# Clearing of the second forget-gate attention tile set: one whole-region GpSimd memset, with the constant rows written on VectorE

A Trainium2 kernel in raw Bass, reviewed for correctness before it was run.

## The reference

~~~python
import jax, jax.numpy as jnp
from jax import lax
import numpy as np
D_MODEL = 1024
BATCH = 1
SEQ = 512
DEPTH = 1
MEM_LEN = 256
FOX_HEADS = 8
FOX_HEAD_DIM = 64
DSA_HEADS = 8
DSA_HEAD_DIM = 64
IDX_HEADS = 8
IDX_DIM = 64
MEM_HEADS = 4
MEM_HEAD_DIM = 128
BRANCH_WIDTH = 512
N_BRANCHES = 3
D_FF = 2816
ROPE_THETA = 10000.0
Q_BLOCK = 128
TOPK_MAX = 256
EPS = 1e-6
SPLIT_SIZES = (
    BRANCH_WIDTH, BRANCH_WIDTH, BRANCH_WIDTH,
    FOX_HEADS,
    BRANCH_WIDTH, DSA_HEAD_DIM, DSA_HEAD_DIM,
    IDX_HEADS * IDX_DIM, IDX_DIM, IDX_HEADS,
    BRANCH_WIDTH,
    N_BRANCHES * D_MODEL,
)
SPLIT_POINTS = tuple(int(v) for v in np.cumsum(SPLIT_SIZES)[:-1])
D_IN = int(sum(SPLIT_SIZES))
def rmsnorm(x, g):
    xf = x.astype(jnp.float32)
    y = xf * lax.rsqrt(jnp.mean(xf * xf, axis=-1, keepdims=True) + EPS)
    return (y * g.astype(jnp.float32)).astype(x.dtype)
def swiglu(x, w_gate, w_up, w_down):
    return (jax.nn.silu(x @ w_gate) * (x @ w_up)) @ w_down
def rope_tables(positions, dim, dtype):
    inv_freq = ROPE_THETA ** (-jnp.arange(0, dim, 2, dtype=jnp.float32) / dim)
    ang = positions.astype(jnp.float32)[..., None] * inv_freq
    return jnp.cos(ang)[:, :, None, :].astype(dtype), jnp.sin(ang)[:, :, None, :].astype(dtype)
def rope(x, cos, sin):
    x1, x2 = jnp.split(x, 2, axis=-1)
    return jnp.concatenate([x1 * cos - x2 * sin, x2 * cos + x1 * sin], axis=-1)
def to_blocks(a):
    B, S = a.shape[:2]
    return a.reshape((B, S // Q_BLOCK, Q_BLOCK) + a.shape[2:]).swapaxes(0, 1)
def from_blocks(a):
    nb, B, Q = a.shape[:3]
    return a.swapaxes(0, 1).reshape((B, nb * Q) + a.shape[3:])
def fox_attention(q, k, v, logf):
    B, S, H, hd = q.shape
    c = jnp.cumsum(logf, axis=1)
    c_keys = c.transpose(0, 2, 1)
    key_pos = jnp.arange(S)
    scale = hd ** -0.5
    def block(args):
        qi, ci, bi = args
        qpos = bi * Q_BLOCK + jnp.arange(Q_BLOCK)
        s = jnp.einsum('bqhd,bkhd->bhqk', qi, k).astype(jnp.float32) * scale
        s = s + ci.transpose(0, 2, 1)[..., None] - c_keys[:, :, None, :]
        s = jnp.where(key_pos[None, :] <= qpos[:, None], s, -jnp.inf)
        p = jax.nn.softmax(s, axis=-1)
        return jnp.einsum('bhqk,bkhd->bqhd', p.astype(v.dtype), v)
    out = lax.map(block, (to_blocks(q), to_blocks(c), jnp.arange(S // Q_BLOCK)))
    return from_blocks(out).reshape(B, S, H * hd)
def dsa_attention(q, k, v, iq, ik, iw, k_sel):
    B, S, H, hd = q.shape
    key_pos = jnp.arange(S)
    scale = hd ** -0.5
    gather = jax.vmap(lambda a, i: a[i])
    def block(args):
        qi, iqi, iwi, bi = args
        qpos = bi * Q_BLOCK + jnp.arange(Q_BLOCK)
        sc = jnp.einsum('bqhd,bkd->bqhk', iqi, ik).astype(jnp.float32)
        score = jnp.einsum('bqh,bqhk->bqk', iwi.astype(jnp.float32), jax.nn.relu(sc))
        score = jnp.where((key_pos[None, :] <= qpos[:, None])[None], score, -jnp.inf)
        _, idx = lax.top_k(score, k_sel)
        valid = idx <= qpos[None, :, None]
        ks = gather(k, idx)
        vs = gather(v, idx)
        s = jnp.einsum('bqhd,bqkd->bqhk', qi, ks).astype(jnp.float32) * scale
        s = jnp.where(valid[:, :, None, :], s, -jnp.inf)
        p = jax.nn.softmax(s, axis=-1)
        return jnp.einsum('bqhk,bqkd->bqhd', p.astype(vs.dtype), vs)
    out = lax.map(block, (to_blocks(q), to_blocks(iq), to_blocks(iw), jnp.arange(S // Q_BLOCK)))
    return from_blocks(out).reshape(B, S, H * hd)
def memory_attention(q, km, vm):
    B, S, H, hd = q.shape
    s = jnp.einsum('bshd,bmhd->bhsm', q, km).astype(jnp.float32) * hd ** -0.5
    p = jax.nn.softmax(s, axis=-1)
    return jnp.einsum('bhsm,bmhd->bshd', p.astype(vm.dtype), vm).reshape(B, S, H * hd)
def first_inputs(seed: int = 0) -> dict:
    key = jax.random.key(seed)
    ks = jax.random.split(key, 24)
    f32 = jnp.float32
    def w(k, shape, fan_in):
        return jax.random.normal(k, shape, f32) * fan_in ** -0.5
    def gain(k, shape):
        return 1.0 + 0.02 * jax.random.normal(k, shape, f32)
    L = DEPTH
    return {
        "x": jax.random.normal(ks[0], (BATCH, SEQ, D_MODEL), f32),
        "mem": jax.random.normal(ks[1], (BATCH, MEM_LEN, D_MODEL), f32),
        "positions": jnp.broadcast_to(jnp.arange(SEQ, dtype=jnp.int32), (BATCH, SEQ)),
        "ffn1_norm": gain(ks[2], (L, D_MODEL)),
        "ffn1_w_gate": w(ks[3], (L, D_MODEL, D_FF), D_MODEL),
        "ffn1_w_up": w(ks[4], (L, D_MODEL, D_FF), D_MODEL),
        "ffn1_w_down": w(ks[5], (L, D_FF, D_MODEL), D_FF),
        "mix_norm": gain(ks[6], (L, D_MODEL)),
        "mem_norm": gain(ks[7], (L, D_MODEL)),
        "w_in": w(ks[8], (L, D_MODEL, D_IN), D_MODEL),
        "b_forget": 3.0 + 0.5 * jax.random.normal(ks[9], (L, FOX_HEADS), f32),
        "fox_q_norm": gain(ks[10], (L, FOX_HEAD_DIM)),
        "fox_k_norm": gain(ks[11], (L, FOX_HEAD_DIM)),
        "dsa_q_norm": gain(ks[12], (L, DSA_HEAD_DIM)),
        "dsa_k_norm": gain(ks[13], (L, DSA_HEAD_DIM)),
        "mem_q_norm": gain(ks[14], (L, MEM_HEAD_DIM)),
        "mem_k_norm": gain(ks[15], (L, MEM_HEAD_DIM)),
        "w_mem_kv": w(ks[16], (L, D_MODEL, 2 * BRANCH_WIDTH), D_MODEL),
        "w_branch": w(ks[17], (L, N_BRANCHES, BRANCH_WIDTH, D_MODEL), BRANCH_WIDTH),
        "w_out": w(ks[18], (L, D_MODEL, D_MODEL), D_MODEL),
        "ffn2_norm": gain(ks[19], (L, D_MODEL)),
        "ffn2_w_gate": w(ks[20], (L, D_MODEL, D_FF), D_MODEL),
        "ffn2_w_up": w(ks[21], (L, D_MODEL, D_FF), D_MODEL),
        "ffn2_w_down": w(ks[22], (L, D_FF, D_MODEL), D_FF),
    }
def first_block(x, mem, positions, ffn1_norm, ffn1_w_gate, ffn1_w_up, ffn1_w_down, mix_norm,
              mem_norm, w_in, b_forget, fox_q_norm, fox_k_norm, dsa_q_norm, dsa_k_norm,
              mem_q_norm, mem_k_norm, w_mem_kv, w_branch, w_out, ffn2_norm, ffn2_w_gate,
              ffn2_w_up, ffn2_w_down):
    B, S, D = x.shape
    M = mem.shape[1]
    k_sel = min(TOPK_MAX, S // 4)
    cos, sin = rope_tables(positions, DSA_HEAD_DIM, x.dtype)
    cos_i, sin_i = rope_tables(positions, IDX_DIM, x.dtype)
    h = x
    for l in range(DEPTH):
        h = h + 0.5 * swiglu(rmsnorm(h, ffn1_norm[l]), ffn1_w_gate[l], ffn1_w_up[l], ffn1_w_down[l])
        u = rmsnorm(h, mix_norm[l])
        (fq, fk, fv, ff, dq, dk, dv, iq, ik, iw, mq, g) = jnp.split(u @ w_in[l], SPLIT_POINTS, axis=-1)
        fq = rmsnorm(fq.reshape(B, S, FOX_HEADS, FOX_HEAD_DIM), fox_q_norm[l])
        fk = rmsnorm(fk.reshape(B, S, FOX_HEADS, FOX_HEAD_DIM), fox_k_norm[l])
        fv = fv.reshape(B, S, FOX_HEADS, FOX_HEAD_DIM)
        logf = jax.nn.log_sigmoid(ff.astype(jnp.float32) + b_forget[l].astype(jnp.float32))
        o_a = fox_attention(fq, fk, fv, logf)
        dq = rope(rmsnorm(dq.reshape(B, S, DSA_HEADS, DSA_HEAD_DIM), dsa_q_norm[l]), cos, sin)
        dk = rope(rmsnorm(dk[:, :, None, :], dsa_k_norm[l]), cos, sin)[:, :, 0, :]
        iq = rope(iq.reshape(B, S, IDX_HEADS, IDX_DIM), cos_i, sin_i)
        ik = rope(ik[:, :, None, :], cos_i, sin_i)[:, :, 0, :]
        iw = iw * (IDX_HEADS ** -0.5 * IDX_DIM ** -0.5)
        o_b = dsa_attention(dq, dk, dv, iq, ik, iw, k_sel)
        km, vm = jnp.split(rmsnorm(mem, mem_norm[l]) @ w_mem_kv[l], 2, axis=-1)
        km = rmsnorm(km.reshape(B, M, MEM_HEADS, MEM_HEAD_DIM), mem_k_norm[l])
        vm = vm.reshape(B, M, MEM_HEADS, MEM_HEAD_DIM)
        mq = rmsnorm(mq.reshape(B, S, MEM_HEADS, MEM_HEAD_DIM), mem_q_norm[l])
        o_c = memory_attention(mq, km, vm)
        branches = jnp.stack([o_a, o_b, o_c], axis=2)
        proj = jnp.einsum('bsnw,nwd->bsnd', branches, w_branch[l])
        gates = jax.nn.sigmoid(g.reshape(B, S, N_BRANCHES, D))
        h = h + jnp.sum(gates * proj, axis=2) @ w_out[l]
        h = h + 0.5 * swiglu(rmsnorm(h, ffn2_norm[l]), ffn2_w_gate[l], ffn2_w_up[l], ffn2_w_down[l])
    return h
HEAD_DIM = 64
N_HEADS_A = 8
N_KV_A = 2
N_HEADS_B = 8
N_KV_B = 2
WIDTH_A = N_HEADS_A * HEAD_DIM
WIDTH_B = N_HEADS_B * HEAD_DIM
MIX_WIDTH = WIDTH_A + WIDTH_B
WINDOW = 128
GRID_W = 64
D_FF_2 = ((8 * D_MODEL + 3 * 256 - 1) // (3 * 256)) * 256
IN_COLS = (N_HEADS_A + 2 * N_KV_A + N_HEADS_B + 2 * N_KV_B) * HEAD_DIM
SPLITS = tuple(int(s) for s in np.cumsum([WIDTH_A, N_KV_A * HEAD_DIM, N_KV_A * HEAD_DIM,
                                           WIDTH_B, N_KV_B * HEAD_DIM])[:])
def rms_norm(x, g):
    xf = x.astype(jnp.float32)
    y = xf * lax.rsqrt(jnp.mean(xf * xf, axis=-1, keepdims=True) + EPS)
    return (y * g.astype(jnp.float32)).astype(x.dtype)
def apply_rope(x, ang):
    cos = jnp.cos(ang)[None, :, None, :].astype(x.dtype)
    sin = jnp.sin(ang)[None, :, None, :].astype(x.dtype)
    x1, x2 = jnp.split(x, 2, axis=-1)
    return jnp.concatenate([x1 * cos - x2 * sin, x2 * cos + x1 * sin], axis=-1)
def global_attention(q, k, v):
    B, S, Hq, D = q.shape
    Hkv = k.shape[2]
    G = Hq // Hkv
    nb = S // Q_BLOCK
    qb = q.reshape(B, nb, Q_BLOCK, Hkv, G, D).transpose(1, 0, 2, 3, 4, 5)
    scale = D ** -0.5
    def one_block(qi):
        s = jnp.einsum('bqkgd,bskd->bkgqs', qi, k).astype(jnp.float32) * scale
        p = jax.nn.softmax(s, axis=-1).astype(v.dtype)
        return jnp.einsum('bkgqs,bskd->bqkgd', p, v)
    o = lax.map(one_block, qb)
    return o.transpose(1, 0, 2, 3, 4, 5).reshape(B, S, Hq * D)
def window_attention(q, k, v, sink):
    B, S, Hq, D = q.shape
    Hkv = k.shape[2]
    G = Hq // Hkv
    nb = S // Q_BLOCK
    C = 3 * Q_BLOCK
    qb = q.reshape(B, nb, Q_BLOCK, Hkv, G, D)
    pad = ((0, 0), (Q_BLOCK, Q_BLOCK), (0, 0), (0, 0))
    kp = jnp.pad(k, pad).reshape(B, nb + 2, Q_BLOCK, Hkv, D)
    vp = jnp.pad(v, pad).reshape(B, nb + 2, Q_BLOCK, Hkv, D)
    kb = jnp.concatenate([kp[:, :-2], kp[:, 1:-1], kp[:, 2:]], axis=2)
    vb = jnp.concatenate([vp[:, :-2], vp[:, 1:-1], vp[:, 2:]], axis=2)
    scale = D ** -0.5
    s = jnp.einsum('bnqkgd,bnckd->bnkgqc', qb, kb).astype(jnp.float32) * scale
    blk = jnp.arange(nb)[:, None, None]
    qpos = blk * Q_BLOCK + jnp.arange(Q_BLOCK)[None, :, None]
    kpos = (blk - 1) * Q_BLOCK + jnp.arange(C)[None, None, :]
    valid = (jnp.abs(kpos - qpos) <= WINDOW) & (kpos >= 0) & (kpos < S)
    s = jnp.where(valid[None, :, None, None], s, -jnp.inf)
    sink_l = sink.astype(jnp.float32).reshape(1, 1, Hkv, G, 1, 1)
    m = jnp.maximum(jnp.max(s, axis=-1, keepdims=True), sink_l)
    e = jnp.exp(s - m)
    den = jnp.sum(e, axis=-1, keepdims=True) + jnp.exp(sink_l - m)
    p = (e / den).astype(v.dtype)
    o = jnp.einsum('bnkgqc,bnckd->bnqkgd', p, vb)
    return o.reshape(B, S, Hq * D)
def second_inputs(seed: int = 0) -> dict:
    key = jax.random.key(seed)
    ks = jax.random.split(key, 16)
    f32 = jnp.float32
    def gain(k, n):
        return 1.0 + 0.05 * jax.random.normal(k, (DEPTH, n), f32)
    def dense(k, fan_in, fan_out):
        return jax.random.normal(k, (DEPTH, fan_in, fan_out), f32) * fan_in ** -0.5
    return {
        "x": jax.random.normal(ks[0], (BATCH, SEQ, D_MODEL), f32),
        "norm_mix_pre": gain(ks[1], D_MODEL),
        "w_in": dense(ks[2], D_MODEL, IN_COLS),
        "q_norm_a": gain(ks[3], HEAD_DIM),
        "k_norm_a": gain(ks[4], HEAD_DIM),
        "sink_b": 0.5 * jax.random.normal(ks[5], (DEPTH, N_HEADS_B), f32),
        "group_norm_a": gain(ks[6], WIDTH_A),
        "group_norm_b": gain(ks[7], WIDTH_B),
        "w_out": dense(ks[8], MIX_WIDTH, D_MODEL),
        "norm_mix_post": gain(ks[9], D_MODEL),
        "norm_ffn_pre": gain(ks[10], D_MODEL),
        "w_gate": dense(ks[11], D_MODEL, D_FF_2),
        "w_up": dense(ks[12], D_MODEL, D_FF_2),
        "w_down": dense(ks[13], D_FF_2, D_MODEL),
        "norm_ffn_post": gain(ks[14], D_MODEL),
    }
def second_block(x, norm_mix_pre, w_in, q_norm_a, k_norm_a, sink_b, group_norm_a, group_norm_b,
              w_out, norm_mix_post, norm_ffn_pre, w_gate, w_up, w_down, norm_ffn_post):
    B, S, _ = x.shape
    rows = S // GRID_W
    t = jnp.arange(S, dtype=jnp.float32)
    row = jnp.broadcast_to(jnp.arange(rows, dtype=jnp.float32)[:, None], (rows, GRID_W)).reshape(S)
    col = jnp.broadcast_to(jnp.arange(GRID_W, dtype=jnp.float32)[None, :], (rows, GRID_W)).reshape(S)
    ax_pairs = HEAD_DIM // 4
    freq_ax = ROPE_THETA ** (-jnp.arange(ax_pairs, dtype=jnp.float32) / ax_pairs)
    ang_axial = jnp.concatenate([row[:, None] * freq_ax[None, :], col[:, None] * freq_ax[None, :]], axis=-1)
    n_pairs = HEAD_DIM // 2
    freq_1d = ROPE_THETA ** (-jnp.arange(n_pairs, dtype=jnp.float32) / n_pairs)
    ang_1d = t[:, None] * freq_1d[None, :]
    for l in range(DEPTH):
        h = rms_norm(x, norm_mix_pre[l])
        proj = h @ w_in[l]
        qa, ka, va, qb, kb, vb = jnp.split(proj, SPLITS, axis=-1)
        qa = apply_rope(rms_norm(qa.reshape(B, S, N_HEADS_A, HEAD_DIM), q_norm_a[l]), ang_axial)
        ka = apply_rope(rms_norm(ka.reshape(B, S, N_KV_A, HEAD_DIM), k_norm_a[l]), ang_axial)
        va = va.reshape(B, S, N_KV_A, HEAD_DIM)
        out_a = global_attention(qa, ka, va)
        qb = apply_rope(qb.reshape(B, S, N_HEADS_B, HEAD_DIM), ang_1d)
        kb = apply_rope(kb.reshape(B, S, N_KV_B, HEAD_DIM), ang_1d)
        vb = vb.reshape(B, S, N_KV_B, HEAD_DIM)
        out_b = window_attention(qb, kb, vb, sink_b[l])
        mixed = jnp.concatenate([rms_norm(out_a, group_norm_a[l]),
                                 rms_norm(out_b, group_norm_b[l])], axis=-1) @ w_out[l]
        x = x + rms_norm(mixed, norm_mix_post[l])
        h = rms_norm(x, norm_ffn_pre[l])
        f = (jax.nn.silu(h @ w_gate[l]) * (h @ w_up[l])) @ w_down[l]
        x = x + rms_norm(f, norm_ffn_post[l])
    return x
def setup_inputs(seed=0):
    out = dict(first_inputs(seed))
    for name, value in second_inputs(seed + 1).items():
        if name != "x":
            out[name + "_2"] = value
    return out
def reference(
    x, mem, positions, ffn1_norm, ffn1_w_gate, ffn1_w_up, ffn1_w_down, mix_norm, mem_norm, w_in,
    b_forget, fox_q_norm, fox_k_norm, dsa_q_norm, dsa_k_norm, mem_q_norm, mem_k_norm, w_mem_kv,
    w_branch, w_out, ffn2_norm, ffn2_w_gate, ffn2_w_up, ffn2_w_down, norm_mix_pre_2, w_in_2,
    q_norm_a_2, k_norm_a_2, sink_b_2, group_norm_a_2, group_norm_b_2, w_out_2, norm_mix_post_2,
    norm_ffn_pre_2, w_gate_2, w_up_2, w_down_2, norm_ffn_post_2,
):
    x = first_block(
        x, mem, positions, ffn1_norm, ffn1_w_gate, ffn1_w_up, ffn1_w_down, mix_norm, mem_norm,
        w_in, b_forget, fox_q_norm, fox_k_norm, dsa_q_norm, dsa_k_norm, mem_q_norm, mem_k_norm,
        w_mem_kv, w_branch, w_out, ffn2_norm, ffn2_w_gate, ffn2_w_up, ffn2_w_down,
    )
    return second_block(
        x, norm_mix_pre_2, w_in_2, q_norm_a_2, k_norm_a_2, sink_b_2, group_norm_a_2,
        group_norm_b_2, w_out_2, norm_mix_post_2, norm_ffn_pre_2, w_gate_2, w_up_2, w_down_2,
        norm_ffn_post_2,
    )
_drawn_inputs = setup_inputs
def setup_inputs(seed=0):
    import zlib
    import numpy as np
    out = dict(_drawn_inputs(seed))
    spreads = {}
    factors = {'ffn1_norm': 3.6,
     'mix_norm': 3.261,
     'mem_norm': 8.0,
     'fox_q_norm': 8.0,
     'fox_k_norm': 8.0,
     'dsa_q_norm': 8.0,
     'dsa_k_norm': 8.0,
     'mem_q_norm': 8.0,
     'mem_k_norm': 8.0,
     'ffn2_norm': 5.041,
     'sink_b_2': 64.0,
     'norm_mix_pre_2': 7.77,
     'q_norm_a_2': 8.0,
     'k_norm_a_2': 8.0,
     'group_norm_a_2': 8.0,
     'group_norm_b_2': 8.0,
     'norm_mix_post_2': 8.0,
     'norm_ffn_pre_2': 8.0,
     'norm_ffn_post_2': 8.0}
    for name, (base, spread) in spreads.items():
        noise = np.random.default_rng([zlib.crc32(name.encode()), seed]).standard_normal(out[name].shape)
        drawn = base * np.exp(spread * noise) if base else spread * noise
        out[name] = __import__('jax').numpy.asarray(drawn.astype(out[name].dtype))
    for name, factor in factors.items():
        out[name] = (out[name] * factor).astype(out[name].dtype)
    return out
~~~

## The kernel before

This version failed with a data race:

~~~text
RaceCondition: Serialization hazard (Pool instruction with Q7 core 4 writing SBUF partitions 64-79 then Pool instruction with Q7 core 0 writing SBUF partitions 64-79): the earlier instruction is Pool instruction #197 and engine Pool is only synchronized with Pool instructions through #196 when the current instruction issues; two Q7 cores both reading, or both writing, the same 16 SBUF partitions at the same time can corrupt data and hang the Pool engine (seen on trn2 hardware). Make the Pool engine wait for the earlier instruction's completion before it issues the current one.
Earlier instruction:
I-1171 :  PL TensorTensor wait:S[hi_done]>=92 out=[dt.float32r@w_lo_51_set+1024:[[2048, 128], [1, 1024]]] in=[dt.float32@raw_49_set+3072:[[4096, 128], [1, 1024]], dt.float32@w_hi_50_set+1024:[[2048, 128], [1, 1024]]] op=AluOpType.subtract  update:S[split_ready]++1
Current instruction:
I-1173 :  PL Memset wait:S[a_o]>=4 out=[dt.float32@f2_q0h_116_set+32768:[[512, 64], [1, 512]]] mode=Const constant=0 
~~~

Parts that the change does not touch are left out, as marked.

~~~python
from contextlib import ExitStack
import concourse.bass as bass
from concourse import mybir
ALU = mybir.AluOpType
ACT = mybir.ActivationFunctionType
AX = mybir.AxisListType
F32 = mybir.dt.float32
F32R = mybir.dt.float32r
I32 = mybir.dt.int32
P = 128
D = 1024
S = 512
MEM = 256
FF = 2816
HD = 64
KC = D // P
FT = FF // P
TT = S // P
MT = MEM // P
TOPK = 128
TOP_ROUNDS = TOPK // 8
N_ANGLE = 17
EPS = 1e-6
NEG = -1e30
TAKEN = -3e38
BW = 512
HEADS = 8
SIZES = (BW, BW, BW, HEADS, BW, HD, HD, BW, HD, HEADS, BW, 3 * D)
OFF = [sum(SIZES[:i]) for i in range(len(SIZES))]
FQ, FK, FV, FG, DQ, DK, DV, IQ, IK, IW, MQ, GT = OFF
D_IN = sum(SIZES)
QA, KA, VA, QB, KB, VB = 0, 512, 640, 768, 1280, 1408
D_IN2 = 1536
(G_F1, G_MIX, G_MEM, G_F2, G_PRE2, G_GN, G_POST2, G_FPRE2, G_FPOST2) = range(0, 72, 8)
G_FQ, G_FK, G_DQ, G_DK, G_MQ, G_MK, G_QA, G_KA, G_BF = range(72, 81)
N_GAIN = 82
C_ID, C_ONE, C_BLK, C_ROT, C_CAUSAL, C_UP, C_LOW, C_FREQ, C_SIGN = (
    0, 128, 256, 384, 512, 640, 768, 896, 897)
N_CONST = 898
U_GU1 = 0
U_DN1 = U_GU1 + 2 * FT
U_PREP = U_DN1 + FT
U_MEM = U_PREP + 4
U_FOX = U_MEM + 16
U_GATE = U_FOX + 16
U_BR = U_GATE + 24
U_WO = U_BR + 12
# ... lines 48 to 53 left out
N_UNITS = U_DN3 + FT
RAW = 4
SPL = 2
def two_blocks(nc, t, out):
    ctx = ExitStack()
    with ctx:
        def sem(name):
            return ctx.enter_context(nc.semaphore(name))
# ... lines 62 to 94 left out
        W = [work[:, i, :] for i in range(10)]
# ... lines 96 to 101 left out
        base = top[0]
        u_at = base
        u_hi = at("u_hi", [P, KC, S], u_at, F32R)
        u_lo = at("u_lo", [P, KC, S], u_at + 16384, F32R)
        o_at = u_at + 32768
        x_at = o_at + 24576
        s_at = x_at + 24576
        assert s_at + 49152 <= nc.sbuf_usable_end, (s_at + 49152, nc.sbuf_usable_end)
        a_at = o_at
        x_tok = at("x_tok", [P, TT, D], a_at)
        gain_rows = at("gain_rows", [N_GAIN, P], a_at + 16384)
        pos_i = at("pos_i", [P, S], a_at + FT * 4096, I32)
        hid_hi = at("hid_hi", [P, FT, S], a_at, F32R)
        hid_lo = at("hid_lo", [P, FT, S], a_at + FT * 2048, F32R)
        oT = at("oT", [P, 12, S], o_at)
        score = at("score", [P, TT, S], o_at + 4 * 2048)
        iq = at("iq", [P, 4, S], x_at)
        topmask = at("topmask", [P, TT, S], x_at, F32R)
        dq = at("dq", [P, 4, S], x_at + 8192)
        ik = at("ik", [P, S], x_at + 16384)
        dk = at("dk", [P, S], x_at + 18432)
        dvT = at("dvT", [P, S], x_at + 20480)
        c_sum = at("c_sum", [32 + HEADS, S], x_at + 22528, F32R)
        m_tok = at("m_tok", [P, MT, D], s_at)
        mT = at("mT", [P, KC, MEM], s_at + 8192)
        m_hi = at("m_hi", [P, KC, MEM], s_at + 16384, F32R)
        m_lo = at("m_lo", [P, KC, MEM], s_at + 24576, F32R)
        SPREAD = (0, S, 2 * S, 3 * S)
        CAUSAL_AT = (0, 4 * P, 7 * P, 9 * P)
        def lay(tag, a, shapes):
            d = {}
            for n, shape in shapes:
                d[n] = at(tag + n, shape, a, F32R)
                a += size(shape)
            return d, a
        def values_of(nk, ncol):
            return ("vh", [P, nk, ncol]), ("vl", [P, nk, ncol])
        def tiles(*names):
            return tuple((n, [P, S]) for n in names)
        CAUSAL_P = ("ph", [P, 10 * P]), ("pl", [P, 10 * P])
        MASKED_K = tiles("k0h", "k0l", "k1h", "k1l")
        MEM_TILES = tiles("qh", "ql") + (("kh", [P, MEM]), ("kl", [P, MEM])) + values_of(MT, P)
        mst, e_at = lay("m_", s_at + 32768, MEM_TILES + (("ph", [P, 2 * S]), ("pl", [P, 2 * S])))
        assert e_at <= s_at + 49152
        mst2, m_end = lay("m2_", o_at, MEM_TILES)
        assert m_end <= o_at + 8192
        k_raw = at("k_raw", [P, S], x_at + 22528)
        FOX_TILES = tiles("q0h", "q0l", "q1h", "q1l") + MASKED_K
        fst, e_at = lay("f_", s_at, FOX_TILES + values_of(TT, 3 * HD) + CAUSAL_P)
        fst2, e_at = lay("f2_", e_at, FOX_TILES)
        assert e_at <= s_at + 49152
        v2, e_at = lay("f2_", o_at + 8192, values_of(TT, 3 * HD))
        assert e_at <= o_at + 16384
        for st, first, offset in ((mst2, mst, SPREAD), (fst2, fst, CAUSAL_AT)):
            st |= {"ph": first["ph"], "pl": first["pl"], "off": offset}
            first["off"] = offset
        fst2 |= v2
        sig = at("sig", [P, 24, S], s_at)
        i_at = s_at + 12 * 2048
        ist, _ = lay("i_", i_at, MASKED_K + (("qh", [P, 4, S]), ("ql", [P, 4, S])))
        q_later = [(at(f"d_qh{k}", [P, S], a, F32R), at(f"d_ql{k}", [P, S], b, F32R))
                   for k, a, b in ((1, work_at + 2048, work_at + 2 * 2048), (2, x_at + 16384, x_at + 20480),
                                   (3, x_at + 22528, work_at))]
        dst, e_at = lay("d_", u_at, tiles("qh", "ql") + MASKED_K + values_of(TT, 3 * HD) + CAUSAL_P)
        dst["off"] = CAUSAL_AT
        assert e_at <= o_at
        o_hi = at("o_hi", [P, 12, S], u_at, F32R)
        o_lo = at("o_lo", [P, 12, S], x_at, F32R)
        mix_lo = at("mix_lo", [P, KC, S], u_at + 24576, F32R)
        mix_hi = at("mix_hi", [P, KC, S], u_at + 24576 + 16384, F32R)
        o2T = at("o2T", [P, KC, S], a_at)
        tab2 = at("tab2", [P, 4, S], a_at + 16384)
        b2a = a_at + 24576
        ast, b2a = lay("a_", b2a, MASKED_K + values_of(TT, 3 * HD))
        bst, b2a = lay("b_", b2a, MASKED_K + values_of(TT, 3 * HD))
        p2, e_at = lay("p2_", u_at, (("ph", [P, TT * S]), ("pl", [P, TT * S])))
        assert e_at <= o_at
        ast |= p2
        bst |= p2
        ast["off"] = bst["off"] = SPREAD
        qa2, qb2 = [], []
        for i in range(4):
            for name, q in (("a", qa2), ("b", qb2)):
                q.append((at(f"q2{name}h{i}", [P, S], b2a, F32R), at(f"q2{name}l{i}", [P, S], b2a + 2048, F32R)))
                b2a += 4096
        raw_a = at("raw_a", [P, 3, S], b2a)
        raw_b = at("raw_b", [P, 2, S], b2a + 3 * 2048)
        turn_tmp = at("turn_tmp", [P, S], b2a + 5 * 2048)
        assert b2a + 6 * 2048 <= nc.sbuf_usable_end
        ou_hi = at("ou_hi", [P, KC, S], u_at + 16384, F32R)
        ou_lo = at("ou_lo", [P, KC, S], a_at, F32R)
        fT = at("fT", [P, KC, S], u_at)
        mo = at("mo", [P, KC, S], a_at + 16384)
        out_tok = at("out_tok", [P, 2, D], a_at)
        c_dram = nc.dram_tensor("forget_sums", (2, HEADS, S), F32, kind="Internal").ap()
        bank = [ctx.enter_context(nc.psum_tensor(f"bank{i}", [P, S], F32)) for i in range(8)]
        raw_loaded = [sem(f"raw_loaded{i}") for i in range(RAW)]
        c_stored = sem("c_stored")
        tab_scaled, qa_raw, g_part = sem("tab_scaled"), sem("qa_raw"), sem("g_part")
        c_two, g_raw = sem("c_two"), sem("g_raw")
        hi_done = sem("hi_done")
        split_ready = sem("split_ready")
        unit_done = sem("unit_done")
        ld_const, ld_gain, ld_x, ld_pos, ld_mem, ld_tab, ld_sink, ld_c = (
# ... lines 206 to 220 left out
        a_s, a_max, a_neg, a_shift, a_t, a_e, a_pl, a_pv, a_o, a_den, a_rec, a_out = (
            sem("a_" + n) for n in ("s", "max", "neg", "shift", "t", "e", "pl", "pv", "o", "den", "rec", "out"))
        iw_t, iw_ready, fg, fg_a, c_ready, c_one = (
            sem(n) for n in ("iw_t", "iw_ready", "fg", "fg_a", "c_ready", "c_one"))
        ix_s, ix_relu, ix_acc, tk_max, tk_rep, tk_mask = (
            sem(n) for n in ("ix_s", "ix_relu", "ix_acc", "tk_max", "tk_rep", "tk_mask"))
# ... lines 227 to 235 left out
        BRANCH_ORDER = 0, 2, 1
        HALVES = slice(0, HD), slice(HD, P)
        @block.sync
        def _(sp):
# ... lines 240 to 245 left out
            def unit(u, slot, dst, src):
                if not (isinstance(u, int) and u < RAW):
                    free = value(u - RAW + 1)
                    sp.wait_ge(split_ready, 1)
                    sp.wait_ge(split_ready, free)
                sp.dma_start(dst, src).then_inc(raw_loaded[slot], 16)
            def panel(u, slot, w, a):
# ... lines 253 to 289 left out
            with sp.Fori(0, 4) as i:
                for k, a in enumerate((FQ, FK, FV, DQ)):
                    panel(U_FOX + 4 * i + k, (U_FOX + k) % RAW, w_in, a + i * P)
            with sp.Fori(0, 6) as i:
                for k in range(4):
# ... lines 295 to 315 left out
            for m in range(KC):
                slot = (U_WO2 + m) % RAW
                sp.wait_ge(split_ready, U_WO2 + m - RAW + 1)
                for ab in range(2):
                    for e in range(2):
                        rows = t["w_out_2"][0][512 * ab + 256 * e:512 * ab + 256 * (e + 1), m * P:(m + 1) * P]
                        sp.dma_start(raw_as(slot, KC)[HALVES[e], 4 * ab:4 * ab + 4, :],
                                     rows.rearrange("(j r) n -> r j n", r=HD)).then_inc(raw_loaded[slot], 16)
            ffn(U_GU3, t["w_gate_2"][0], t["w_up_2"][0], t["w_down_2"][0])
# ... lines 325 to 331 left out
        SCALED = {N_MIX: 0, N_MEM: 1, N_POST: 2, N_FPOST: 3}
        SPLITS = {N_F1: 0, N_MIX: 1, N_MEM: 2, N_F2: 3, N_PRE: 4, N_GRP: 5, N_FPRE: 6}
# ... lines 334 to 364 left out
        def pair(st, keys, q=None, extra=None, extra_t=None, sinks=None):
            return [{"st": st, "keys": keys, "q": q or (st[f"q{e}h"], st[f"q{e}l"]), "k": (st[f"k{e}h"], st[f"k{e}l"]),
                     "rows": HALVES[e], "den": HALVES[1 - e], "v": slice(e * HD, e * HD + P), "e": e,
                     "extra": extra, "extra_t": extra_t,
                     "sink": sinks + 4 * e if sinks is not None else None} for e in range(2)]
# ... lines 370 to 404 left out
        def band_t(e, kb, q0, q1):
# ... lines 406 to 410 left out
            return m
        mem_heads = [{"st": st, "keys": memory, "q": (st["qh"], st["ql"]), "k": (st["kh"], st["kl"]),
                      "rows": slice(0, P), "den": None,
                      "v": slice(0, P), "e": 0, "extra": None, "extra_t": None, "sink": None,
                      "q_ready": S_MEM + 3 * i + 2, "v_ready": S_MEM + 3 * i + 3}
                     for i, st in enumerate((mst, mst2, mst, mst2))]
        fox_heads = []
        for p, st in enumerate((fst, fst2, fst, fst2)):
            for job in pair(st, causal, extra=fox_extra, extra_t=fox_extra_t):
                fox_heads.append(job | {"q_ready": S_FOX + 3 * p + 2, "v_ready": S_FOX + 3 * p + 3, "c_ready": 64 * (p + 1)})
        dsa_heads = []
        for k in range(4):
            dsa_heads += pair(dst, causal, q=q_later[k - 1] if k else (dst["qh"], dst["ql"]), extra=dsa_extra, extra_t=dsa_extra_t)
        KEY_A, KEY_B = 1, 0
        V_A, V_B, LAST_B, LAST_A = 8, 11, 9, 10
# ... lines 426 to 433 left out
        S_BANKS, T_BANKS, O_BANKS, DEN_BANK = (0, 1), (2, 3, 4), (6, 7), 5
        SUM_BANK = 4
        I_BANKS = 0, 1, 6
        MEM_BANKS, FOX_BANKS = ((0,), (2, 3), (6,), 7), ((0,), (2, 3), (6, 7), None)
        AUX, Q_BANK, K_BANK = 1, 4, 5
        USUAL = S_BANKS, T_BANKS, O_BANKS, DEN_BANK
        DQ_SUMS, DQ_TURNS = (9, 13, 17, 21), (11, 15, 19, 23)
        PV_LAG = 2
        @block.gpsimd
        def _(pool):
            loaded_value, used_value = pool.alloc_register("loaded_value"), pool.alloc_register("used_value")
            def value(reg, v):
                if isinstance(v, int):
                    return v
                pool.reg_mov(reg, v)
                return reg
            def split(u, k, count):
                first = isinstance(u, int) and u < SPL
                loaded = value(loaded_value, count)
                used = value(used_value, u - SPL + 1)
                pool.wait_ge(raw_loaded[k], 16)
                pool.wait_ge(raw_loaded[k], loaded)
                if not first:
                    pool.wait_ge(unit_done, used)
                s = k % SPL
                pool.tensor_scalar(w_hi[:, s, :], raw[:, k, :], 1.0, 1.0, ALU.mult, ALU.mult).then_inc(hi_done, 1)
                pool.wait_ge(hi_done, u + 1)
                pool.tensor_tensor(w_lo[:, s, :], raw[:, k, :], w_hi[:, s, :].bitcast(F32),
                                   ALU.subtract).then_inc(split_ready, 1)
            def transfers(u):
                if U_PREP <= u < U_PREP + 4 or U_B2 + 2 <= u < U_B2 + 10:
                    return 2
                return 4 if U_WO2 <= u < U_WO2 + KC else 1
            def landed(u):
                return 16 * sum(transfers(v) for v in range(u % RAW, u + 1, RAW))
            def one(u):
                split(u, u % RAW, landed(u))
            def run(a, b):
                while a < b and a % RAW:
                    one(a)
                    a += 1
                if a < b - RAW:
                    n = (b - a) // RAW
                    with pool.Fori(0, n) as i:
                        for k in range(RAW):
                            split(RAW * i + (a + k), k, 16 * i + landed(a + k))
                    a += RAW * n
                for u in range(a, b):
                    one(u)
            def low_part(done, heads, step):
                h, i, kb, t, b = step
                job = heads[h]
                q0, q1 = q_blocks(job["keys"], kb)
                c = slice(q0 * P, q1 * P)
                at_p = slice(job["st"]["off"][kb], job["st"]["off"][kb] + (q1 - q0) * P)
                pool.wait_ge(a_e, done[1] + t + 1)
                pool.tensor_tensor(job["st"]["pl"][:, at_p], prob[b % 3][:, c],
                                   job["st"]["ph"][:, at_p].bitcast(F32), ALU.subtract).then_inc(a_pl, 1)
            def low_parts(done, heads):
                for step in steps_of(heads):
                    if step[2] is not None:
                        low_part(done, heads, step)
            def forget_rows():
                pool.wait_ge(a_o, A_FOX[3])
                for e in range(2):
                    for n in ("qh", "ql", "kh", "kl"):
                        last = pool.memset(fst2[f"{n[0]}{e}{n[1]}"][HALVES[1 - e], :].bitcast(F32), 0.0)
                last.then_inc(c_two, 1)
                pool.wait_ge(c_two, 1)
                for e in range(2):
                    r = HALVES[1 - e].start
                    pool.memset(fst2[f"q{e}h"][r:r + 4, :].bitcast(F32), -1.0)
                    last = pool.memset(fst2[f"k{e}h"][r:r + 4, :].bitcast(F32), 1.0)
                last.then_inc(c_two, 1)
            def mem_and_fox():
                for u in range(U_MEM, U_MEM + 6):
                    one(u)
                steps = steps_of(mem_heads)
                for i in range(4):
                    u = U_MEM + 4 * (i + 1)
                    one(u + 2)
                    low_part(A_MEM, mem_heads, steps[2 * i])
                    low_part(A_MEM, mem_heads, steps[2 * i + 1])
                    for k in (3, 4, 5):
                        one(u + k)
                steps = steps_of(fox_heads)
                for p in range(4):
                    u = U_FOX + 4 * (p + 1)
                    if p == 0:
                        forget_rows()
                    low_part(A_FOX, fox_heads, steps[8 * p])
                    one(u + 2)
                    for k in (1, 2, 3):
                        low_part(A_FOX, fox_heads, steps[8 * p + k])
                    one(u + 3)
                    for k in (4, 5):
                        low_part(A_FOX, fox_heads, steps[8 * p + k])
                    one(u + 4)
                    for k in (6, 7):
                        low_part(A_FOX, fox_heads, steps[8 * p + k])
                    one(u + 5)
            for u in range(RAW):
                one(u)
            run(RAW, U_PREP)
            for u in range(U_PREP, U_MEM):
                one(u)
            mem_and_fox()
            for u in range(U_GATE + 6, U_BR + SPL):
                one(u)
            low_parts(A_DSA, dsa_heads)
            run(U_BR + SPL, U_B2)
            for u in range(U_B2, U_WO2 + SPL):
                one(u)
            low_parts(A_B2, b2_heads)
            for u in range(U_WO2 + SPL, U_GU3 + SPL):
                one(u)
            for c in range(KC):
                pool.wait_ge(n_t, SCALED[N_POST] * KC + c + 1)
                pool.tensor_tensor(hT[:, c, :], hT[:, c, :], W[4 + c % 2], ALU.add).then_inc(x_ready, 1)
            run(U_GU3 + SPL, N_UNITS)
        @block.tensor
        def _(pe):
            def unit_mm(u, outs, rhs_hi, rhs_lo, n=S, per=None, before=None):
                slot = per[0] if per else 0
                pe.wait_ge(split_ready, u + 1)
                for c in range(KC):
                    if before:
# ... lines 561 to 575 left out
            U = (u_hi, u_lo)
# ... lines 577 to 591 left out
            def ffn(fi, u0, ni):
# ... lines 593 to 609 left out
                def down(j, slot, start, stop):
                    pe.wait_ge(split_ready, d0 + j + 1)
                    pe.wait_ge(f_lo, fi * FT + j + 1)
                    for m in (4, 5, 6, 7, 0, 1, 2, 3):
# ... lines 614 to 623 left out
                with pe.Fori(1, FT // 2 - 1) as it:
                    for k in range(2):
                        down(2 * it + k, k, False, False)
                pe.wait_ge(split_ready, d0 + FT - 1)
                pe.wait_ge(f_lo, fi * FT + FT - 1)
                order = [(m, 0) for m in range(4, KC)] + [(m, k) for m in range(4) for k in range(2)]
                order += [(m, 1) for m in range(4, KC)]
                for m, k in order:
                    if (m, k) == (0, 1):
                        pe.wait_ge(split_ready, d0 + FT)
                        pe.wait_ge(f_lo, fi * FT + FT)
                    j = FT - 2 + k
# ... lines 636 to 654 left out
            def attention(done, heads, banks=USUAL):
# ... lines 656 to 675 left out
                def scores_t(h, i, kb, t):
# ... lines 677 to 683 left out
                    if kb is not None:
                        k, q = slice(kb * P, (kb + 1) * P), slice(q0 * P, q1 * P)
                        (qh, ql), (kh, kl) = job["q"], job["k"]
                        pe.matmul(o, kh[:, k], qh[:, q], start=True, stop=False)
                        if job["extra_t"]:
                            for lhs, rhs, c0, c1 in job["extra_t"](job["e"], kb, q0, q1):
                                pe.matmul(b[:, c0:c1], lhs, rhs, start=False, stop=False)
                        pe.matmul(o, kh[:, k], ql[:, q], start=False, stop=False)
                        pe.matmul(o, kl[:, k], qh[:, q], start=False, stop=False)
                    if i == 0:
                        pe.wait_ge(a_shift, h0 + h + 1)
# ... lines 695 to 780 left out
            def chunks(u, b, rhs_hi, rhs_lo, n=S):
                slot = u % SPL
                pe.wait_ge(split_ready, u + 1)
                for c in range(KC):
                    yield c
# ... lines 786 to 820 left out
            def fox_panels(p):
                u, h = U_FOX + 4 * p, H_FOX + 2 * p
                pe.wait_ge(v_raw, VR_FOX + p)
                for c in chunks(u, Q_BANK, *U):
# ... lines 825 to 920 left out
            def index_score(head, qt):
# ... lines 922 to 928 left out
                q, k = slice(qt * P, (qt + 1) * P), slice(0, (qt + 1) * P)
                kh, kl = ist[f"k{e}h"], ist[f"k{e}l"]
                pe.matmul(b, ist["qh"][:, i, q], kh[:, k], start=True, stop=False)
                pe.matmul(b, ist["qh"][:, i, q], kl[:, k], start=False, stop=False)
                pe.matmul(b, ist["ql"][:, i, q], kh[:, k], start=False, stop=True).then_inc(ix_s, 1)
            pe.wait_ge(a_o, A_DSA[3])
            def later_gates():
# ... lines 936 to 958 left out
            def branches(it, first):
                for kk in range(6):
# ... lines 961 to 963 left out
                    if not first or kk >= 3:
                        pe.wait_ge(b_mul, 2 * k - 4)
                    pe.wait_ge(split_ready, U_BR + k + 1)
                    if first and kk < 3:
                        pe.wait_ge(o_split, kk + 1)
# ... lines 969 to 1046 left out
            def w_out_2():
                for m in range(KC):
                    slot, b = m % SPL, 2 * (m % 3)
                    if m >= 3:
                        pe.wait_ge(res, KC + m - 2)
                    pe.wait_ge(split_ready, U_WO2 + m + 1)
                    for c in (0, 4, 1, 5, 2, 6, 3, 7):
                        if m == 0:
# ... lines 1055 to 1082 left out
        def _(act):
# ... lines 1084 to 1193 left out
            def halves_high(dst_, src, s, **kw):
                for e in range(2):
                    last = act.activation(dst_[e][HALVES[e], :], src[HALVES[e], :], ACT.Copy, **kw)
                last.then_inc(s, 1)
            def value_high(vt, b, st):
# ... lines 1199 to 1211 left out
            for k, name in enumerate(("group_norm_a_2", "group_norm_b_2")):
                for e in range(2):
                    act.dma_start(gain_rows[G_GN + 4 * k:G_GN + 4 * k + 4, HALVES[e]],
                                  t[name][0, 256 * e:256 * (e + 1)].rearrange("(c p) -> c p", p=HD)).then_inc(ld_gain, 16)
            for row, name in ((G_FQ, "fox_q_norm"), (G_FK, "fox_k_norm"), (G_DQ, "dsa_q_norm"), (G_DK, "dsa_k_norm"),
# ... lines 1217 to 1262 left out
            def mem_tasks(i):
# ... lines 1264 to 1273 left out
                def q_high():
                    act.wait_ge(h_out, h + 1)
                    copy(st["qh"][:], W[1], s_hi)
                def v_copy():
                    act.wait_ge(s_lo, S_MEM + 3 * i + 1)
                    value_copy(u + 2, Q_BANK, W[1], MEM)
                def k_high():
                    act.wait_ge(h_out, h + 2)
                    copy(st["kh"][:], k_raw[:, 0:MEM], s_hi)
                def v_high():
                    act.wait_ge(v_t, VT_MEM + i + 1)
# ... lines 1285 to 1288 left out
            def fox_tasks(p):
                u, h, st = U_FOX + 4 * p, H_FOX + 2 * p, (fst, fst2)[p % 2]
                def q_square():
                    act.wait_ge(s_lo, S_FOX + 3 * p)
# ... lines 1293 to 1313 left out
            def forget_sums(p):
                st = (fst, fst2)[p % 2]
                act.wait_ge(c_one if p % 2 == 0 else c_two, 2)
                if p >= 2:
                    act.wait_ge(a_o, A_FOX[3] + 2 * p - 2)
                for e in range(2):
                    r = HALVES[1 - e].start
                    sums = c_dram[:, 2 * p + e, :]
                    act.dma_start(st[f"q{e}h"][r:r + 2, :].bitcast(F32), sums).then_inc(ld_c, 16)
# ... lines 1323 to 1404 left out
            for i in range(4):
                copy(ist["qh"][:, i, :], iq[:, i, :], s_hi)
            def gate(n):
                act.wait_ge(unit_done, U_GATE + n + 1)
# ... lines 1409 to 1437 left out
            for k in range(4):
                copy((q_later[k - 1] if k else (dst["qh"],))[0][:], dq[:, k, :], s_hi)
            attend(A_DSA, dsa_heads, lambda r, g: oT[r, 4 + g, :])
            for n in BRANCH_ORDER:
# ... lines 1442 to 1518 left out
        def _(dve):
# ... lines 1520 to 1666 left out
            def halves_low(i, dst_, src, hi):
                dve.wait_ge(s_hi, i + 1)
                for e in range(2):
                    last = dve.tensor_tensor(dst_[e][HALVES[e], :], src[HALVES[e], :], hi[e][HALVES[e], :].bitcast(F32),
                                             ALU.subtract)
                last.then_inc(s_lo, 1)
            def empty_halves(st, names):
                for e in range(2):
                    for n in names:
                        last = dve.memset(st[f"{n[0]}{e}{n[1]}"][HALVES[1 - e], :].bitcast(F32), 0.0)
                return last
            def value_low(i, st, b):
# ... lines 1679 to 1722 left out
            def angles():
# ... lines 1724 to 1728 left out
                ROUND = 12582912.0
                PI = 3.1415925
                TWO_PI = (6.28125, 0.0019350051879882812, 3.0199159819567e-07)
# ... lines 1732 to 1740 left out
                for dst_, turns, quarter in ((W[0], n, 0.0), (W[1], m, 1.5707963267948966)):
                    src = a
                    for part in TWO_PI:
                        link(dve.scalar_tensor_tensor(out=dst_, in0=turns, scalar=-part, in1=src,
                                                      op0=ALU.mult, op1=ALU.add))
                        src = dst_
                    link(dve.tensor_scalar(dst_, dst_, quarter, PI, ALU.add, ALU.min))
                    link(dve.tensor_scalar(dst_, dst_, -PI, None, ALU.max))
                assert step[0] == N_ANGLE
                dve.wait_ge(trig_a, 2)
                link(dve.tensor_scalar(sin1[:], sin1[:], const[:, C_SIGN:C_SIGN + 1], None, ALU.mult))
            ffn(0, U_GU1, N_F1, N_F1, half_residual, angles)
            norm_split(N_MIX, N_MIX, hT, G_MIX, u_hi, u_lo)
            dve.memset(W[6][0:HEADS], 1.0).then_inc(fg, 1)
            dve.wait_ge(r_raw, RR_PREP + 1)
            z, e = W[8][0:HEADS], W[9][0:HEADS]
            dve.tensor_scalar(z, W[7][0:HEADS], gain[0:HEADS, G_BF:G_BF + 1], None, ALU.add).then_inc(fg, 1)
            dve.wait_ge(fg, 2)
            dve.scalar_tensor_tensor(out=e, in0=z, scalar=-1.0, in1=z, op0=ALU.mult, op1=ALU.min).then_inc(fg, 1)
            head_norm(H_PREP, W[0], W[1], G_DK)
            rope(R_PREP, W[2], 6, cos1[:], sin1[:], W[4], ik[:])
            dve.wait_ge(h_out, H_PREP + 1)
            rope(R_PREP + 1, W[1], 7, cos1[:], sin1[:], W[5], dk[:])
            dve.wait_ge(fg_a, 2)
            dve.scalar_tensor_tensor(out=z, in0=z, scalar=0.0, in1=e, op0=ALU.min, op1=ALU.subtract).then_inc(fg, 1)
            dve.wait_ge(fg, 4)
            dve.tensor_tensor_scan(e, W[6][0:HEADS], z, 0.0, ALU.mult, ALU.add).then_inc(fg, 1)
            dve.wait_ge(fg, 5)
            dve.tensor_copy(c_sum[0:HEADS, :], e).then_inc(c_ready, 1)
            dve.wait_ge(c_ready, 1)
            dve.tensor_tensor(c_sum[32:32 + HEADS, :], e, c_sum[0:HEADS, :].bitcast(F32), ALU.subtract).then_inc(c_ready, 1)
            norm_split(N_MEM, N_MEM, mT, G_MEM, m_hi, m_lo, MEM)
            def mem_tasks(i):
                h, s, st = H_MEM + 2 * i, S_MEM + 3 * i, (mst, mst2)[i % 2]
                head_norm(h, W[0], W[1], G_MQ)
                low(s, st["ql"][:], W[1], st["qh"][:])
                head_norm(h + 1, W[2], k_raw, G_MK, MEM)
                low(s + 1, st["kl"][:], k_raw[:, 0:MEM], st["kh"][:])
                low(s + 2, st["vl"][:], bank[AUX][:, 0:MEM].rearrange("p (k n) -> p k n", k=MT), st["vh"][:])
            def fox_tasks(p):
                h, s, st = H_FOX + 2 * p, S_FOX + 3 * p, (fst, fst2)[p % 2]
                q = iq[:, p, :]
                dve.wait_ge(h_out, h)
                rope(R_IQ + p, q, AUX, cos1[:], sin1[:], W[2], q)
                head_norm(h, W[0], W[1], G_FQ)
                halves_low(s, (st["q0l"], st["q1l"]), W[1], (st["q0h"], st["q1h"]))
                head_norm(h + 1, W[2], k_raw, G_FK)
                halves_low(s + 1, (st["k0l"], st["k1l"]), k_raw, (st["k0h"], st["k1h"]))
                value_low(s + 2, st, AUX)
            def forget_rows():
                empty_halves(fst, ("qh", "ql", "kh", "kl")).then_inc(c_one, 1)
                dve.wait_ge(c_one, 1)
                for e in range(2):
                    r = HALVES[1 - e].start
                    dve.memset(fst[f"q{e}h"][r:r + 4, :].bitcast(F32), -1.0)
                    last = dve.memset(fst[f"k{e}h"][r:r + 4, :].bitcast(F32), 1.0)
                last.then_inc(c_one, 1)
            def mem_slot(i):
                maxes, diagonal, output = attention(A_MEM, mem_heads, lambda r, g: oT[r, 8 + g, :], MEM_BANKS)
                for qt in range(TT):
                    maxes(i, qt)
                diagonal(i)
                if i:
                    output(i - 1)
                if i == 1:
                    forget_rows()
                if i < 3:
                    mem_tasks(i + 1)
                else:
                    dve.wait_ge(unit_done, U_FOX)
                    value_ones(fst)
                    fox_tasks(0)
            def fox_slot(p):
                maxes, diagonal, output = attention(A_FOX, fox_heads, lambda r, g: oT[r, g, :], FOX_BANKS)
                for h in (2 * p, 2 * p + 1):
                    for qt in range(TT):
                        maxes(h, qt)
                    diagonal(h)
                if p == 0:
                    attention(A_MEM, mem_heads, lambda r, g: oT[r, 8 + g, :], MEM_BANKS)[2](3)
                    value_ones(fst2)
                else:
                    output(p - 1)
                if p < 3:
                    fox_tasks(p + 1)
                else:
                    output(3)
            def mem_and_fox():
                mem_tasks(0)
                for i in range(4):
                    mem_slot(i)
                for p in range(4):
                    fox_slot(p)
            mem_and_fox()
            empty_halves(ist, ("kh", "kl"))
            halves_low(S_IDX, (ist["k0l"], ist["k1l"]), ik, (ist["k0h"], ist["k1h"]))
            for i in range(4):
                low(S_IDX + 1 + i, ist["ql"][:, i, :], iq[:, i, :], ist["qh"][:, i, :])
            def index_pair(i, first):
                for k in range(6):
                    e, qt = k // 3, 1 + k % 3
                    n = (qt + 1) * P
                    sc, weight = score[:, qt, 0:n], iw_tok[:, qt, bass.ds(2 * i + e, 1)]
                    dve.wait_ge(ix_relu, 6 * i + k + 1)
                    if first and e == 0:
                        dve.tensor_scalar(sc, W[k % 3][:, 0:n], weight, None, ALU.mult).then_inc(ix_acc, 1)
                    else:
                        dve.wait_ge(ix_acc, 6 * i + k - 2)
                        dve.scalar_tensor_tensor(out=sc, in0=W[k % 3][:, 0:n], scalar=weight, in1=sc,
                                                 op0=ALU.mult, op1=ALU.add).then_inc(ix_acc, 1)
            index_pair(0, True)
            with dve.Fori(1, 4) as i:
                index_pair(i, False)
            dve.wait_ge(ix_acc, 24)
            for qt in range(1, TT):
                d = score[:, qt, qt * P:(qt + 1) * P]
                dve.tensor_tensor(d, d, const[:, C_CAUSAL:C_CAUSAL + P], ALU.add).then_inc(tk_rep, 1)
            dve.wait_ge(tk_rep, TT - 1)
            found = dve.alloc_register("found")
            def top_round(r):
                for qt in range(1, TT):
                    dve.max(best8[:, qt, :], score[:, qt, 0:(qt + 1) * P]).then_inc(tk_max, 1)
                for qt in range(1, TT):
                    sc = score[:, qt, 0:(qt + 1) * P]
                    dve.reg_mov(found, (TT - 1) * r + qt)
                    dve.wait_ge(ix_acc, 24)
                    dve.wait_ge(tk_max, found)
                    dve.match_replace(sc, best8[:, qt, :], sc, TAKEN).then_inc(tk_rep, 1)
                dve.reg_mov(found, (TT - 1) * r + 2 * (TT - 1))
                dve.wait_ge(ix_acc, 24)
                dve.wait_ge(tk_rep, found)
# ... lines 1872 to 1881 left out
            halves_low(S_DSA, (dst["k0l"], dst["k1l"]), dk, (dst["k0h"], dst["k1h"]))
            empty_halves(dst, ("kh", "kl"))
            value_ones(dst)
            value_low(S_DSA + 1, dst, 1)
            for k in range(4):
                hi, lo = q_later[k - 1] if k else (dst["qh"], dst["ql"])
                low(S_DSA + 2 + k, lo[:], dq[:, k, :], hi[:])
            attend(A_DSA, dsa_heads, lambda r, g: oT[r, 4 + g, :])
# ... lines 1890 to 1933 left out
            value_ones(bst)
            empty_halves(ast, ("kh", "kl"))
            empty_halves(bst, ("kh", "kl"))
            def mixer_in():
                r_all = W[2]
# ... lines 1939 to 2079 left out
_INS = [
# ... lines 2081 to 2086 left out
def kernel(**inputs):
# ... lines 2088 to 2093 left out
    for name, a in {**given, **constants()}.items():
        arrays[f"in_{name}"] = a
        args[name] = nc.dram_tensor(f"in_{name}", a.shape, mybir.dt.from_np(a.dtype), kind="ExternalInput").ap()
    out = nc.dram_tensor("out_0", (1, S, D), F32, kind="ExternalOutput").ap()
# ... lines 2098 to 2101 left out
~~~

## The change

The second set of masked q/k tiles (`fst2`) needs zeros in the unused half of each tile, plus rows of -1 and 1 that carry the forget-gate sums. GpSimd now clears all eight tiles with one 128-partition memset over a new view, `f2_all`, so each Q7 core writes only its own 16 partitions. VectorE waits for that clear, writes the four constant-row pieces through a shared helper `unit_rows`, and raises `c_two` to the value ScalarE already waits for. GpSimd also waits for its own last weight split before the clear.

~~~diff
--- before.py
+++ after.py
@@ -147,8 +147,9 @@
         assert m_end <= o_at + 8192
         k_raw = at("k_raw", [P, S], x_at + 22528)
         FOX_TILES = tiles("q0h", "q0l", "q1h", "q1l") + MASKED_K
         fst, e_at = lay("f_", s_at, FOX_TILES + values_of(TT, 3 * HD) + CAUSAL_P)
+        f2_all = at("f2_all", [P, 8, S], e_at)
         fst2, e_at = lay("f2_", e_at, FOX_TILES)
         assert e_at <= s_at + 49152
         v2, e_at = lay("f2_", o_at + 8192, values_of(TT, 3 * HD))
         assert e_at <= o_at + 16384
@@ -494,18 +495,10 @@
                     if step[2] is not None:
                         low_part(done, heads, step)
             def forget_rows():
                 pool.wait_ge(a_o, A_FOX[3])
-                for e in range(2):
-                    for n in ("qh", "ql", "kh", "kl"):
-                        last = pool.memset(fst2[f"{n[0]}{e}{n[1]}"][HALVES[1 - e], :].bitcast(F32), 0.0)
-                last.then_inc(c_two, 1)
-                pool.wait_ge(c_two, 1)
-                for e in range(2):
-                    r = HALVES[1 - e].start
-                    pool.memset(fst2[f"q{e}h"][r:r + 4, :].bitcast(F32), -1.0)
-                    last = pool.memset(fst2[f"k{e}h"][r:r + 4, :].bitcast(F32), 1.0)
-                last.then_inc(c_two, 1)
+                pool.wait_ge(split_ready, U_FOX + 6)
+                pool.memset(f2_all[:], 0.0).then_inc(c_two, 1)
             def mem_and_fox():
                 for u in range(U_MEM, U_MEM + 6):
                     one(u)
                 steps = steps_of(mem_heads)
@@ -1786,16 +1779,18 @@
                 halves_low(s, (st["q0l"], st["q1l"]), W[1], (st["q0h"], st["q1h"]))
                 head_norm(h + 1, W[2], k_raw, G_FK)
                 halves_low(s + 1, (st["k0l"], st["k1l"]), k_raw, (st["k0h"], st["k1h"]))
                 value_low(s + 2, st, AUX)
+            def unit_rows(st):
+                for e in range(2):
+                    r = HALVES[1 - e].start
+                    dve.memset(st[f"q{e}h"][r:r + 4, :].bitcast(F32), -1.0)
+                    last = dve.memset(st[f"k{e}h"][r:r + 4, :].bitcast(F32), 1.0)
+                return last
             def forget_rows():
                 empty_halves(fst, ("qh", "ql", "kh", "kl")).then_inc(c_one, 1)
                 dve.wait_ge(c_one, 1)
-                for e in range(2):
-                    r = HALVES[1 - e].start
-                    dve.memset(fst[f"q{e}h"][r:r + 4, :].bitcast(F32), -1.0)
-                    last = dve.memset(fst[f"k{e}h"][r:r + 4, :].bitcast(F32), 1.0)
-                last.then_inc(c_one, 1)
+                unit_rows(fst).then_inc(c_one, 1)
             def mem_slot(i):
                 maxes, diagonal, output = attention(A_MEM, mem_heads, lambda r, g: oT[r, 8 + g, :], MEM_BANKS)
                 for qt in range(TT):
                     maxes(i, qt)
@@ -1818,8 +1813,10 @@
                     diagonal(h)
                 if p == 0:
                     attention(A_MEM, mem_heads, lambda r, g: oT[r, 8 + g, :], MEM_BANKS)[2](3)
                     value_ones(fst2)
+                    dve.wait_ge(c_two, 1)
+                    unit_rows(fst2).then_inc(c_two, 1)
                 else:
                     output(p - 1)
                 if p < 3:
                     fox_tasks(p + 1)
~~~

## The check

The check is the build for the chip, then a run in the instruction-level simulator with its race detector on. The run must end, and the outputs must be finite and agree with the reference within bounds. The ways it can end:

A. it passes
B. a data race: two accesses to the same memory (SBUF, PSUM or DRAM) that nothing orders, a PSUM bank conflict among them
C. a semaphore race: a wait that different increments can meet, or an increment or clear that is not ordered with a wait and can change what the wait sees
D. deadlock or hang: instructions wait on each other for ever, whether the build finds the cycle, the simulator stops, or the run times out
E. NaN or inf turns up in an output or on the way
F. wrong values: finite, but they differ from the reference by more than the check allows
G. a read of memory that was never written or still holds another tile's data, or an access out of bounds
H. the build refuses the kernel: no space, an operand or instruction that the hardware rules do not allow, or a check of the builder such as low-precision accumulation
I. the chip stops the program with an error

## The review, before the run

**Q7 core mapping (the old failure).** The old memset covered 64 partitions starting at 64, so core 0 wrote partitions 64-79 just after core 4 had. `pool.memset(f2_all[:], 0.0)` covers 128 partitions. The other GpSimd compute shown (`split`, `low_part`, the `hT` add) is also full height, so core k stays on 16k..16k+15. No partial-height GpSimd instruction is left in that block. Safe.

**Extent of `f2_all`.** `fst` takes 8·2048 + 2·3072 + 2·5120 = 32768 bytes. `f2_all` therefore starts at s_at+32768 and takes 8·2048 = 16384 bytes, ending at s_at+49152. That is exactly the eight `FOX_TILES` of `fst2`. The `v2` tiles sit at o_at+8192 and are untouched, so `value_ones(fst2)` is not erased.

**Earlier tenant.** The region is also `mst`: 4096 (q) + 2048 (k) + 2048 (v) + 8192 (ph, pl) = 16384 bytes. `ph` and `pl` are shared with `mst2`, so all four memory heads must be finished. `pool.wait_ge(a_o, A_FOX[3])` is 4 in the tool message, one per head. The ScalarE, VectorE and GpSimd writes to `mst` precede the matmuls that come before the increments of `a_o`. This assumes the matmuls that feed the denominator bank precede the increment; that code is not shown.

**Self-wait.** `pool.wait_ge(split_ready, U_FOX + 6)`: U_FOX is 86, so the value is 92. Before `forget_rows`, GpSimd has split units 0..U_MEM+5. Four trips of four more reach U_MEM+21 = U_FOX+5 = 91. That is 92 increments, so the wait is met.

**Wider clear against new data.** The memset now also zeroes the live halves, so it must precede every q/k write of pair 1. VectorE runs `dve.wait_ge(c_two, 1)` before `fox_tasks(1)`, so its `halves_low` writes come after. ScalarE's high halves copy `W[1]` and `k_raw`, which VectorE's `head_norm` produces inside `fox_tasks(1)`. The memory version waits `act.wait_ge(h_out, h + 1)`, and the same handshake carries the order from GpSimd to ScalarE.

**`c_two` counts.** GpSimd adds 1. VectorE waits for 1, writes the rows, then adds 1. ScalarE waits for 2 at p = 1 and p = 3. The second increment cannot come before the first, so no wait can be met by the wrong one. The forget-sum DMAs follow both writers. The matmuls follow through `s_lo` and `ld_c`.

**Values.** Rows r..r+4 get -1 in `q{e}h` and 1 in `k{e}h`, as before. The other rows of the unused half are zero in all eight tiles. At p = 3 the constants persist, because only the sums and live halves are rewritten. `unit_rows(fst)` equals the code it replaces.

**Build.** The VectorE row memsets start at partitions 0 and 64, as in the `fst` version. The big memset is a contiguous three-dimension fp32 pattern in SBUF.

**Deadlock.** VectorE now depends on GpSimd reaching `forget_rows`. GpSimd needs `a_o` at 4 and, for `one(U_FOX + 5)`, `unit_done` at U_FOX+4. Both belong to the last memory head and the first four fox panels. VectorE's part in these, `fox_tasks(0)`, precedes its wait. The preceding `attention(A_MEM, ...)[2](3)` consumes memory head 3's output anyway. The closing edge is ScalarE: `forget_sums(1)` now waits for VectorE to finish `maxes` and `diagonal` of fox heads 0 and 1. If ScalarE called it before exponentials that those scores need, the engines would lock. `q_high` of the same slot needs about the same VectorE progress, so a call after it adds nothing new.

**Least trust.** The position of `forget_sums(1)` in ScalarE's order is hidden. After it come the later fox slots, which the failed run may never have reached.

A 0.66, B 0.12, C 0.03, D 0.08, E 0.01, F 0.05, G 0.02, H 0.02, I 0.01

Forecast: A.

## The result

The version read memory that it had not written, or went out of bounds.

~~~text
RuntimeError: Attempt to read data for sbuf tensor f2_q0h_117 (id: 74) accessed memory that's potentially conflicting with
  - f2_all_116 (line 64, 
~~~

## The repair

A later version passed the same check. Against the failing version:

~~~diff
--- before.py
+++ after.py
@@ -142,19 +142,18 @@
         MASKED_K = tiles("k0h", "k0l", "k1h", "k1l")
         MEM_TILES = tiles("qh", "ql") + (("kh", [P, MEM]), ("kl", [P, MEM])) + values_of(MT, P)
         mst, e_at = lay("m_", s_at + 32768, MEM_TILES + (("ph", [P, 2 * S]), ("pl", [P, 2 * S])))
         assert e_at <= s_at + 49152
         mst2, m_end = lay("m2_", o_at, MEM_TILES)
         assert m_end <= o_at + 8192
         k_raw = at("k_raw", [P, S], x_at + 22528)
         FOX_TILES = tiles("q0h", "q0l", "q1h", "q1l") + MASKED_K
         fst, e_at = lay("f_", s_at, FOX_TILES + values_of(TT, 3 * HD) + CAUSAL_P)
-        f2_all = at("f2_all", [P, 8, S], e_at)
         fst2, e_at = lay("f2_", e_at, FOX_TILES)
         assert e_at <= s_at + 49152
         v2, e_at = lay("f2_", o_at + 8192, values_of(TT, 3 * HD))
         assert e_at <= o_at + 16384
         for st, first, offset in ((mst2, mst, SPREAD), (fst2, fst, CAUSAL_AT)):
             st |= {"ph": first["ph"], "pl": first["pl"], "off": offset}
             first["off"] = offset
         fst2 |= v2
         sig = at("sig", [P, 24, S], s_at)
@@ -491,19 +490,22 @@
                 pool.tensor_tensor(job["st"]["pl"][:, at_p], prob[b % 3][:, c],
                                    job["st"]["ph"][:, at_p].bitcast(F32), ALU.subtract).then_inc(a_pl, 1)
             def low_parts(done, heads):
                 for step in steps_of(heads):
                     if step[2] is not None:
                         low_part(done, heads, step)
             def forget_rows():
                 pool.wait_ge(a_o, A_FOX[3])
                 pool.wait_ge(split_ready, U_FOX + 6)
-                pool.memset(f2_all[:], 0.0).then_inc(c_two, 1)
+                for e in range(2):
+                    for n in ("qh", "ql", "kh", "kl"):
+                        last = pool.memset(fst2[f"{n[0]}{e}{n[1]}"][:].bitcast(F32), 0.0)
+                last.then_inc(c_two, 1)
             def mem_and_fox():
                 for u in range(U_MEM, U_MEM + 6):
                     one(u)
                 steps = steps_of(mem_heads)
                 for i in range(4):
                     u = U_MEM + 4 * (i + 1)
                     one(u + 2)
                     low_part(A_MEM, mem_heads, steps[2 * i])
                     low_part(A_MEM, mem_heads, steps[2 * i + 1])
@@ -1300,19 +1302,19 @@
                     act.wait_ge(h_out, h + 2)
                     halves_high((st["k0h"], st["k1h"]), k_raw, s_hi)
                 def v_high():
                     value_high(VT_FOX + p, AUX, st)
                 def other():
                     raw_copy(u + 3, K_BANK, dq[:, p, :])
                 return q_square, k_square, stds, q_high, v_copy, k_high, v_high, other
             def forget_sums(p):
                 st = (fst, fst2)[p % 2]
-                act.wait_ge(c_one if p % 2 == 0 else c_two, 2)
+                act.wait_ge((c_one, c_two)[p % 2], 2)
                 if p >= 2:
                     act.wait_ge(a_o, A_FOX[3] + 2 * p - 2)
                 for e in range(2):
                     r = HALVES[1 - e].start
                     sums = c_dram[:, 2 * p + e, :]
                     act.dma_start(st[f"q{e}h"][r:r + 2, :].bitcast(F32), sums).then_inc(ld_c, 16)
                     act.dma_start(st[f"k{e}h"][r + 2:r + 4, :].bitcast(F32), sums).then_inc(ld_c, 16)
             def load_exp():
                 act.activation(root_one[:, 0:1], ones[:, 0:1], ACT.Exp)
~~~

## Which parts matter

Each of these was run through the same check:

- only the part of the repair at lines 500 to 500 (from `pool.memset(f2_all[:], 0.0).then_inc(c_two, 1)`) of the failing version: passed the check
- only the part of the repair at lines 1309 to 1309 (from `act.wait_ge(c_one if p % 2 == 0 else c_two, 2)`) of the failing version: read memory that it had not written, or went out of bounds, as before

## Why

**The fault.** The clear went through a different tensor name from the one the reads use. These lines declare the second name and write through it:

`f2_all = at("f2_all", [P, 8, S], e_at)`
`pool.memset(f2_all[:], 0.0).then_inc(c_two, 1)`

`f2_all` starts at the same `e_at` as `fst2, e_at = lay("f2_", e_at, FOX_TILES)`. It covers 8·2048 = 16384 bytes per partition, which is exactly the eight tiles of `FOX_TILES`. The bytes are therefore right and the zeros are right. To the simulator, however, `f2_all` and `f2_q0h` are two tensors lying over each other. It refuses a read through one of bytes whose last writer was the other.

**Which bytes stay under the wrong name.** Later writers use the `fst2` names but do not cover the unused half of each tile. Take `q0h` (e = 0), where `r = HALVES[1 - e].start` is 64.

- `unit_rows(fst2)` rewrites partitions 64–67 with -1.
- The DMA into `st[f"q{e}h"][r:r + 2, :]` rewrites 64–65.
- The live half, partitions 0–63, is written as data of the second fox pair.
- Partitions 68–127 are written by no printed line after the memset.

Those 60 partitions still belong to `f2_all`. The low tiles `ql` and `kl` get no constant rows at all, so their whole unused half stays with it.

The score matmuls read full height: `pe.matmul(o, kh[:, k], qh[:, q], start=True, stop=False)` takes all 128 partitions of both operands. Read as `f2_q0h`, this fits the tool's message: data for `f2_q0h_117` is "potentially conflicting with" `f2_all_116`. The old code cleared the unused half of each `fst2[...]` tile under its own name, though its run stopped at the data race on those memsets, before these reads.

**The repair.** The hunk at line 500 removes the fault. It replaces the single memset with eight, `pool.memset(fst2[f"{n[0]}{e}{n[1]}"][:].bitcast(F32), 0.0)`, one for each tile that is later read. That part alone passed.

Each memset still spans all 128 partitions, so the Q7-core hazard of the earlier version does not return. The semaphore plan is unchanged: GpSimd adds one to `c_two` after the last memset.

With the line-500 part alone, the `f2_all` declaration was still in place, so declaring the overlapping tensor is not the fault. Writing through it is. Deleting the declaration is tidying.

The change from `c_one if p % 2 == 0 else c_two` to `(c_one, c_two)[p % 2]` picks the same semaphore for every p. Alone, it failed as before.

**Cure or silence.** The bytes, the values and the order against other engines do not change. The repair brings the names into line with what the check tracks; the code shows no wrong data being cured.

**Not settled.** The message as printed does not name the reading instruction. The first score matmul of the second fox pair is the likely one. `halves_low` also reads `f2_q0h`, but only the live half, which had been rewritten under its own name. Whether ownership is tracked per byte or more coarsely is not shown either.

## On a chip

Probably only the checker objects: the memset would put the same zeros in the same bytes, ordered by the same `c_two` waits. This rests on the code's address arithmetic and on the Trainium skill's page "SBUF — State Buffer", by which an engine operand is a start address with steps and counts, so it carries no tensor name. Nothing was run on a chip.

## The review in hindsight

The miss is in "Extent of `f2_all`". The review showed that the view ends at s_at+49152 and concluded "That is exactly the eight `FOX_TILES` of `fst2`". It took equal addresses to be enough and did not ask under which tensor name the bytes are written and then read.

The same gap recurs under "Values": "The other rows of the unused half are zero in all eight tiles." That sentence names the very rows at fault. No printed line rewrites them through an `fst2` name, while `kh[:, k]` and `qh[:, q]` read them at full height. Comparing the name in `pool.memset(f2_all[:], 0.0)` with the names in `FOX_TILES` would have shown it before any run. G received 0.02.

The suspicion about where ScalarE calls `forget_sums(1)` was not borne out: the version that passed keeps the same waits on `c_two`. The reading of the Q7 mapping was right, since full-height memsets passed in the repair. So were the `c_two` counts, which the repair leaves as they were.

## What to carry to other kernels

When a change adds a second tensor over bytes that already have a name, to write several tiles at once, follow each byte from its last writer to its reader by name as well as by address. A part that is read without having been rewritten under the reader's name, such as padding or a masked half, can be refused by the simulator as belonging to the other tensor, even when its value is right. Clear each tile through the handle that will read it; here eight full-height memsets passed where one over an alias did not.
